# Convolution and attention mixer with top-4 mixture of experts, 256 tokens

A Trainium2 kernel in raw Bass, and a series of changes to it. Each change is traced through the code, then its result is given.

The Tensor engine first projects the normalised input piece by piece into banks 0 to 2, and then multiplies 96 expert matrices (gate, up and down for 32 experts) with eight rows per partition each. Sync streams those matrices into six buffers in `pairs`: `rows_full` tells the Tensor engine that rows have landed, and `piece_done` (two increments a matrix) and `rows_done` tell Sync that rows are used up. For most experts the tokens are gathered through `sel` into bank 6 (`G`), the gate and up products go to banks 4 (`A`) and 5 (`B`), and the down product goes to bank 7 (`DN`). The weighted results are scattered into the four accumulators `Y` in banks 0 to 3, which also receive the weighted down bias through `wT` and the residual through `add_x`. The Scalar and Vector engines evacuate and transform the banks, and counting semaphores alone order the five instruction streams; at the end `Y` is normalised, multiplied by `g_final` and stored.

## The inputs

The reference program's inputs, by name, type and shape:

~~~text
x: float32 [1, 256, 1024]
g_mix: float32 [1024]
w_in: float32 [1024, 5376]
b_in: float32 [5376]
conv_w: float32 [31, 1024]
conv_b: float32 [1024]
conv_ln_g: float32 [1024]
conv_ln_b: float32 [1024]
w_conv_out: float32 [1024, 1024]
b_conv_out: float32 [1024]
attn_sinks: float32 [16]
w_attn_out: float32 [1024, 1024]
b_attn_out: float32 [1024]
w_out: float32 [1024, 1024]
g_ffn: float32 [1024]
w_router: float32 [1024, 32]
b_router: float32 [32]
w_gate: float32 [32, 1024, 1024]
b_gate: float32 [32, 1024]
w_up: float32 [32, 1024, 1024]
b_up: float32 [32, 1024]
w_down: float32 [32, 1024, 1024]
b_down: float32 [32, 1024]
g_final: float32 [1024]
~~~

## The kernel

This version passes the check below. Parts that the changes do not touch are left out, as marked.

~~~python
import concourse.bass as bass
from concourse import mybir
from contextlib import ExitStack
P = 128
D = 1024
T = 256
TT = T // P
C = D // P
KTAPS = 31
HD = 64
NH = 16
NE = 32
TOPK = 4
CAP = 64
EPS = 1e-5
PARTS = 3
LIMIT = 7.0
ALPHA = 1.702
SCALE = HD ** -0.5
SLOPES = [2.0 ** (-8.0 * (h + 1) / NH) for h in range(NH)]
NEG = -1e30
NONE = -3e38
TAKEN = 3e38
LW = NE + 8 - TOPK
EXTRA = T * TOPK // CAP - 1
PASSES = T // CAP
NBLK = NE + EXTRA
SLOTS = 12
SHIFT = 1
PIECE = 2048
COLS = PIECE // C
KPP = PIECE // D
N_GLU, N_Q, N_KV = 2 * D, D, 2 * 2 * HD
GLU_COLS = [off + COLS * i for i in range(D // COLS) for off in (0, D)]
IN_COLS = GLU_COLS + [N_GLU + COLS * i for i in range((N_Q + N_KV + 2 * D) // COLS)]
NZ = len(IN_COLS)
N_GLUP = len(GLU_COLS)
N_QP = N_Q // COLS
KV_PIECE = N_GLUP + N_QP
GATE0 = KV_PIECE + 1
NO = D // COLS
NW = D // (P * KPP)
# ... lines 43 to 45 left out
FRONT = WOUT0 + NW
EROWS = 4
EPIECE = EROWS * D
EW = D // (P * EROWS)
MROWS = EW * EROWS
MATRIX = EW * EPIECE
MPE = 3 * EW
NM = 3 * NE
PAIRS = 6
FURTHER_PAIRS = (0, 3, 4)
LOOP0 = 3
ROUNDS = PAIRS // 3
LEAD = MPE - 2 * EW
def matrix_source(n):
    if n < 2:
        return 0, n
    if n == NM - 1:
        return NE - 1, 2
    b, j = divmod(n + 1, 3)
    return (b, j) if j < 2 else (b - 1, j)
WHOLES = range(3 * PAIRS, NM - 10)
LOOPS = range(LOOP0, (NM - 10) // PAIRS)
ROW_PARTS = {n: [(0, 4), (4, 8)] for n in range(3)}
ROW_PARTS[3] = [(0, 4), (4, 6), (6, 8)]
ROW_PARTS[4] = [(4, 8), (0, 2), (2, 4)]
ROW_PARTS[5] = [(4, 6), (0, 2), (2, 3), (6, 7), (3, 4), (7, 8)]
ROW_PARTS[6] = [(0, 1), (1, 2), (2, 4), (4, 6), (6, 8)]
for _n in range(7, 2 * PAIRS):
    ROW_PARTS[_n] = [(0, 2), (2, 4), (4, 6), (6, 8)]
ROW_PARTS[NM - 1] = [(0, 4), (4, 6), (6, 7), (7, 8)]
ROWS_USED = {n: (0, 1, 5) if n == 0 else (1, 5) for n in range(PAIRS)}
def rows_used(n, row):
    return sum(len(ROWS_USED[k]) for k in range(n)) + ROWS_USED[n].index(row) + 1
def parts_of(n):
    return ROW_PARTS.get(n, [(0, MROWS)] if n in WHOLES else [(0, EROWS), (EROWS, MROWS)])
def landed(n, lo):
    return 16 * sum(1 for k in range(n % PAIRS, n + 1, PAIRS) for first, _ in parts_of(k) if first == lo)
VEC = {}
# ... lines 84 to 88 left out
VROWS = _row
NEW_PARTS = ([(0, 512), (512, 1024)], [(0, 512), (512, 768), (768, 1024)])
def build(nc, t_in, out):
    f32, bf16, i32 = mybir.dt.float32, mybir.dt.bfloat16, mybir.dt.int32
    ALU = mybir.AluOpType
    ACT = mybir.ActivationFunctionType
    X = mybir.AxisListType.X
    ctx = ExitStack()
    with ctx:
        def sb(name, shape, dt=f32):
            return ctx.enter_context(nc.sbuf_tensor(name, shape, dt))
        def sem(name):
            return ctx.enter_context(nc.semaphore(name))
        U_LEN, ATTN_LEN = C * (KTAPS - 1 + T), 9 * 4 * P
# ... lines 103 to 114 left out
        def part(off, *dims):
            n = 1
            for d in dims:
                n *= d
            ap = arena[:, off:off + n]
            return ap.rearrange("p (a b) -> p a b", a=dims[0]) if len(dims) == 2 else ap
# ... lines 121 to 224 left out
        bank = [ctx.enter_context(nc.psum_tensor(f"bank{i}", [P, 512], f32)) for i in range(8)]
        Y = [[bank[2 * t + h] for h in range(2)] for t in range(TT)]
        A, B, G, DN = bank[4], bank[5], bank[6], bank[7]
        ROW_BANKS = (7, 2)
        RESIDUAL_BANKS = ((3, 4), (5, 6, 7))
        ROUTER_BANKS = ((2, 3), (5, 6, 7))
        LOGIT_PARTS = [bank[4][:, T + t * P:T + (t + 1) * P] for t in range(TT)]
        RANKS = [bank[3][:, 0:NE], bank[4][:, NE:2 * NE]]
        COUNTS = bank[4][:, 2 * NE:3 * NE]
        FIRST_COLUMNS = [[bank[6][:, c * CAP:(c + 1) * CAP] for c in range(C)],
                         [bank[(5, 7)[c // 4]][:, c % 4 * CAP:(c % 4 + 1) * CAP] for c in range(C)]]
        LOGITS = [bank[4][:, 128 + t * NE:128 + (t + 1) * NE] for t in range(TT)]
# ... lines 237 to 280 left out
        y_done, gain_on, ysum_ready, last_half = sem("y_done"), sem("gain_on"), sem("ysum_ready"), sem("last_half")
        def vec(name, c, rows=slice(0, P)):
            return vecs[rows, VEC[name][0] + c:VEC[name][0] + c + 1]
        def by_cols(n):
            return ring[:, (n + SHIFT) % SLOTS, :].rearrange("p (c n) -> p c n", c=C)
        def by_rows(n):
            return ring[:, (n + SHIFT) % SLOTS, :].rearrange("p (k n) -> p k n", k=KPP)
        def in_rows(flat):
            return flat.rearrange("q (p k) -> q p k", k=MROWS)
        def by_eights(flat):
            return flat.rearrange("q (k p) -> q p k", k=MROWS)
        def arrived(eng, n, later=0):
            eng.wait_ge(slot_full[n % SLOTS], 16 * (n // SLOTS + 1) + 16 * later)
        def matrix_rows(n):
            pair = n % PAIRS if n < NM else FURTHER_PAIRS[n - NM]
            return pairs[pair].rearrange("p (k n) -> p k n", k=MROWS)
        block = ctx.enter_context(nc.Block())
        @block.sync
        def _(sp):
            for t in range(TT):
                sp.dma_start(x[:, t, :], t_in["x"][0, t * P:(t + 1) * P, :]).then_inc(x_loaded[t], 16)
            sp.dma_start(vrows[0:C, :], t_in["g_mix"].rearrange("(c p) -> c p", p=P)).then_inc(gmix_loaded, 16)
            def fetch(n, dst, src):
                if n >= SLOTS:
                    sp.wait_ge(piece_done, n - SLOTS + 1)
                sp.dma_start(dst, src).then_inc(slot_full[n % SLOTS], 16)
            w_in = t_in["w_in"].rearrange("(c p) n -> p c n", p=P)
            for n, col in enumerate(IN_COLS):
# ... lines 309 to 323 left out
            def load(n, lo, hi, full, e, j):
                rows = t_in[("w_gate", "w_up", "w_down")[j]].rearrange("e (p k) n -> e p k n", k=MROWS)
                if isinstance(e, int):
                    src = rows[e, :, lo:hi, :].rearrange("p k n -> p (k n)")
                else:
                    src = rows[bass.ds(e, 1), :, lo:hi, :].rearrange("a p k n -> p (a k n)")
                sp.dma_start(pairs[n % PAIRS][:, lo * D:hi * D], src).then_inc(full, 16)
            def first_rows(n, lo, free, value):
                sp.wait_ge(free, value)
                load(n, lo, dict(parts_of(n))[lo], rows_full[n, lo], *matrix_source(n))
            def refill(n, lo, hi):
                was = n - PAIRS
                if was in ROWS_USED and hi - 1 in ROWS_USED[was]:
                    sp.wait_ge(rows_done, rows_used(was, hi - 1))
                else:
                    sp.wait_ge(piece_done, FRONT + EW * was + (hi + EROWS - 1) // EROWS)
                load(n, lo, hi, rows_full[n % PAIRS, lo], *matrix_source(n))
# ... lines 341 to 354 left out
            first_rows(5, 2, piece_done, WOUT0 + 2)
            first_rows(4, 0, piece_done, WOUT0 + 3)
            first_rows(5, 6, xh_ready, 1)
            first_rows(4, 2, piece_done, FRONT)
            first_rows(5, 3, piece_done, FRONT)
            first_rows(5, 7, xh_ready, TT)
            for n in range(PAIRS, WHOLES[0]):
                for lo, hi in parts_of(n):
                    refill(n, lo, hi)
            with sp.Fori(LOOPS[0], LOOPS[-1] + 1) as cycle:
                for i in range(PAIRS):
                    b, j = divmod(i + 1, 3)
                    sp.wait_ge(piece_done, cycle * (PAIRS * EW) + (FRONT + EW * (i - PAIRS) + EW))
                    load(i, 0, MROWS, rows_full[i, 0], cycle * ROUNDS + (b if j < 2 else b - 1), j)
            for n in range((LOOPS[-1] + 1) * PAIRS, NM):
                for lo, hi in parts_of(n):
                    refill(n, lo, hi)
            sp.wait_ge(piece_done, FRONT + EW * (NM - 3))
            sp.dma_start(gfin, t_in["g_final"].partition_broadcast(P)).then_inc(gfin_loaded, 16)
            sp.wait_ge(n_ready, 1)
            n_blocks = sp.value_load(nblk_i[0:1, 0:1], min_val=NE, max_val=NBLK)
            with sp.If(NE < n_blocks):
                sp.wait_ge(ov_ready, 1)
                sp.wait_ge(piece_done, FRONT + NE * MPE)
# ... lines 379 to 385 left out
            for t in range(TT):
                for h in range(2):
                    if (t, h) == (1, 1):
                        sp.wait_ge(last_half, 1)
                    else:
                        sp.wait_ge(ysum_ready, 2 * t + h + 1)
                    sp.dma_start(out[0, t * P:(t + 1) * P, h * 512:(h + 1) * 512],
                                 ysum[:, t, h * 512:(h + 1) * 512]).then_inc(out_stored, 16)
            sp.wait_ge(out_stored, 16 * 2 * TT)
        @block.gpsimd
        def _(pool):
            own = [0]
            def step(ins):
                own[0] += 1
                ins.then_inc(consts, 1)
                pool.wait_ge(consts, own[0])
# ... lines 402 to 443 left out
        def _(act):
            act.preload_act_table(ACT.Sqrt)
            act.wait_ge(consts, 3)
            for t in range(TT):
                act.wait_ge(x_loaded[t], 16)
                act.activation(xh[:, t, :], x[:, t, :], ACT.Square, accum_out=ss[:, 0, t:t + 1]).then_inc(squares, 1)
                act.wait_ge(squares, t + 1)
                act.activation(std[:, 0, t:t + 1], ss[:, 0, t:t + 1], ACT.Sqrt, scale=1.0 / D, bias=eps[:, 0:1]).then_inc(stds, 1)
            for t in range(TT):
                act.wait_ge(row_done, t + 1)
                act.activation(rstd_row[:, t * P:(t + 1) * P], bank[ROW_BANKS[t]][:, 0:P], ACT.Copy).then_inc(row_out, 1)
            act.wait_ge(vecs_out, 2)
            def evacuate(n, dst, func=ACT.Identity):
                act.wait_ge(piece_done, n + 1)
                for j in range(2):
                    last = act.activation(dst[j], bank[n % 3][:, j * T:(j + 1) * T], func,
                                          bias=vec("b_in", IN_COLS[n] // P + j))
                return last.then_inc(z_out, 1)
# ... lines 462 to 483 left out
            act.activation(vT[:], bank[KV_PIECE % 3][:, T:2 * T], ACT.Identity,
                           bias=vec("b_in", IN_COLS[KV_PIECE] // P + 1)).then_inc(z_out, 1)
            act.wait_ge(z_out, KV_PIECE + 1)
            for g in range(2):
                act.dma_start(kpad[(1 - g) * HD:(2 - g) * HD, g, :], kpad[g * HD:(g + 1) * HD, g, :]).then_inc(k_swapped, 16)
            def gate_piece(i):
                evacuate(GATE0 + i, [gates[:, 2 * i + j, :] for j in range(2)])
            def transposed_probs(q):
                if q >= 1:
                    act.wait_ge(pv_done, q)
                for k in range(3):
                    act.wait_ge(pt_done, 3 * q + k + 1)
                    act.activation(pt[:, k, :], bank[6 + k % 2][:], ACT.Copy).then_inc(pt_out, 1)
            def attention_out(q):
                act.wait_ge(pv_done, q + 1)
                for n in range(TT):
                    last = act.activation(oT[:, 2 * q:2 * q + 2, n * P:(n + 1) * P],
                                          bank[6 + n][:, 0:T].rearrange("p (c s) -> p c s", c=2), ACT.Copy)
                last.then_inc(ot_out, 1)
            def exponentials(q):
                act.wait_ge(s_masked, q + 1)
                for j in range(4):
                    for n, (lo, hi) in enumerate(((0, P), (P, 3 * P))):
                        act.activation(sc[:, q % 2, j, lo:hi], sc[:, q % 2, j, lo:hi], ACT.Exp, scale=SCALE,
                                       bias=sneg[:, q % 2, n, j:j + 1], accum_out=ssum[:, q % 2, n, j:j + 1])
                act.activation(ssnk[:, q % 2], ssnk[:, q % 2], ACT.Exp).then_inc(exps, 1)
# ... lines 510 to 519 left out
            act.wait_ge(ln_var, 1)
            act.activation(ln_stds, bank[3][:, 0:T], ACT.Sqrt, scale=1.0 / D, bias=eps[:, 0:1]).then_inc(ln_std, 1)
            attention_out(0)
            act.preload_act_table(ACT.Sigmoid)
            gate_piece(6)
            transposed_probs(1)
            for c in range(C):
                if c % 4 == 0:
                    act.wait_ge(ln_z, c // 4 + 1)
                act.activation(sq[:, c, :], cen[:, c, :], ACT.Sigmoid, scale=vec("conv_ln_g", c),
                               bias=vec("conv_ln_b", c)).then_inc(ln_sig, 1)
            gate_piece(7)
            attention_out(1)
# ... lines 533 to 540 left out
            act.wait_ge(cw_out, 1)
            act.wait_ge(bgu_loaded, 32 * PARTS)
            act.activation(bias_h, bias_rest, ACT.Copy).then_inc(bias_cut, 1)
            for k in range(1, PARTS):
# ... lines 545 to 549 left out
            act.preload_act_table(ACT.Sqrt)
            act.wait_ge(bias_cut, PARTS)
            def new_x_square(t, k):
                lo, hi = NEW_PARTS[t][k]
                act.wait_ge(xnew_ready, len(NEW_PARTS[0]) * t + k + 1)
                if t == 1:
                    act.wait_ge(squares_new, k + 1)
                act.activation((xg, over(xT, 0, 512))[k % 2][:, 0:hi - lo], x[:, t, lo:hi], ACT.Square,
                               accum_out=ss_new[:, t, k:k + 1]).then_inc(squares_new, 1)
            def new_std(t):
                act.wait_ge(ss_sum, t + 1)
                act.activation(std[:, 1, t:t + 1], ss[:, 1, t:t + 1], ACT.Sqrt, scale=1.0 / D,
                               bias=eps[:, 0:1]).then_inc(stds_new, 1)
            def new_x_normed(t):
                act.wait_ge(rstd_new, t + 1)
                act.wait_ge(parts_done, t + 1)
                act.activation(by_eights(xh[:, t, :]), in_rows(x[:, t, :]), ACT.Copy, scale=rstd[:, 1, t:t + 1]).then_inc(xh_ready, 1)
            new_x_square(0, 0)
            new_x_square(0, 1)
# ... lines 569 to 578 left out
            def copy_xg(k):
                act.wait_ge(gathered, k)
                act.activation(xg, G[:], ACT.Copy).then_inc(xg_out, 1)
            def copy_y(done, src=DN, dst=yb):
                act.wait_ge(piece_done, done)
                act.activation(dst, src[:], ACT.Copy).then_inc(yb_out, 1)
            def moe_block(b, then_gather=True, y_before=True, y_after=False, sw=swT, columns=actT):
                act.wait_ge(gmin_ready, b + 1)
                act.activation(sig, gmin, ACT.Sigmoid, scale=ALPHA).then_inc(sig_ready, 1)
                if not then_gather:
                    act.preload_act_table(ACT.Sqrt)
                if then_gather:
                    act.wait_ge(act_steps, 2 * b + 1)
                    copy_xg(b + 1)
                if y_before:
                    copy_y(b * MPE + (FRONT - LEAD + MPE))
                act.wait_ge(actT_done, b + 1)
                act.activation(columns, A[:].rearrange("p (k h s) -> p k h s", k=4, h=2), ACT.Copy).then_inc(actT_out, 1)
                act.wait_ge(swT_done, b + 2)
                act.activation(sw, B[:, 0:T].rearrange("p (t s) -> p t s", t=TT), ACT.Copy).then_inc(swT_out, 1)
                if y_after:
                    copy_y(b * MPE + (FRONT + MPE))
# ... lines 601 to 608 left out
            n_blocks = act.value_load(nblk_i[0:1, 0:1], min_val=NE, max_val=NBLK)
            with act.If(NE < n_blocks):
                copy_xg(NE)
                with act.Fori(NE, NBLK) as b:
                    with act.If(b < n_blocks):
                        moe_block(b, y_before=False, y_after=True)
                act.preload_act_table(ACT.Sqrt)
            def square(t, h):
                act.wait_ge(y_done, 2 * t + h + 1)
                if t == 1:
                    act.wait_ge(squares, TT + h + 1)
                act.activation((gmin, hidden)[h], Y[t][h][:], ACT.Square, accum_out=ss[:, 2 + h, t:t + 1]).then_inc(squares, 1)
            def y_std(t):
                act.wait_ge(squares_dve, t + 1)
                act.activation(std[:, 0, t:t + 1], ss[:, 1, t:t + 1], ACT.Sqrt, scale=1.0 / D,
                               bias=eps[:, 0:1]).then_inc(stds, 1)
            square(0, 0)
            square(0, 1)
            square(1, 0)
            y_std(0)
            act.wait_ge(gain_on, 2)
            square(1, 1)
            y_std(1)
            act.wait_ge(rstd_ready, TT)
            act.wait_ge(gain_on, 2)
            act.activation(ysum[:, 1, 512:], ysum[:, 1, 512:], ACT.Copy, scale=rstd[:, 0, 1:2]).then_inc(last_half, 1)
        @block.vector
        def _(dv):
            own = [0]
            def step(ins):
                own[0] += 1
                ins.then_inc(dve, 1)
                dv.wait_ge(dve, own[0])
            dv.wait_ge(consts, 2)
            for t in range(TT):
                dv.wait_ge(stds, t + 1)
                step(dv.reciprocal(rstd[:, 0, t:t + 1], std[:, 0, t:t + 1]))
                dv.tensor_scalar(diag[:, t, :], ident[:], rstd[:, 0, t:t + 1], None, ALU.mult).then_inc(diag_ready, 1)
                if t == 0:
                    dv.wait_ge(gmixT, 1)
# ... lines 649 to 656 left out
            dv.wait_ge(consts, 2)
            dv.reduce_sum(ident4[:], ident[:].rearrange("p (g e) -> p e g", e=NE), axis=X).then_inc(ident4_ready, 1)
            dv.wait_ge(vecsT, 1)
            dv.tensor_copy(vecs[:, C:], bank[6][:, C:VROWS]).then_inc(vecs_out, 1)
# ... lines 661 to 724 left out
            def further_blocks():
                NP = PASSES - 1
                own = [0]
                def step(ins):
                    own[0] += 1
                    ins.then_inc(ov_step, 1)
                    dv.wait_ge(ov_step, own[0])
# ... lines 732 to 742 left out
                step(dv.tensor_tensor(tab, tab, ff.unsqueeze(1).to_broadcast([P, EXTRA, NP * NE]), ALU.mult))
                def picked(dst, values):
                    step(dv.tensor_tensor(tab2, tab, values.unsqueeze(1).to_broadcast([P, EXTRA, NP * NE]), ALU.mult))
                    step(dv.reduce_sum(dst, tab2, axis=X))
# ... lines 747 to 766 left out
            dv.wait_ge(ln_mean, 1)
            dv.tensor_scalar(ln_means, bank[3][:, 0:T], 1.0 / D, None, ALU.mult).then_inc(mean_out, 1)
            dv.wait_ge(mean_out, 1)
            dv.tensor_tensor(cen[:], cv[:], ln_means.unsqueeze(1).to_broadcast([P, C, T]), ALU.subtract).then_inc(ln_cen, 1)
# ... lines 771 to 796 left out
            def bias_less(k):
                dv.wait_ge(bias_cut, k)
                for p in range(k, PARTS):
                    rows = slice(p * NE, (p + 1) * NE)
                    last = dv.tensor_tensor(bias_rest[rows, :], bias_rest[rows, :], bias_h[rows, :], ALU.subtract)
                last.then_inc(bias_left, 1)
# ... lines 803 to 810 left out
            def add_residual(t, k):
                lo, hi = NEW_PARTS[t][k]
                if (t, k) == (TT - 1, len(NEW_PARTS[1]) - 1):
                    dv.wait_ge(piece_done, FRONT)
                else:
                    dv.wait_ge(residual_done, len(NEW_PARTS[0]) * t + k + 1)
                dv.tensor_tensor(x[:, t, lo:hi], x[:, t, lo:hi], bank[RESIDUAL_BANKS[t][k]][:, 0:hi - lo], ALU.add).then_inc(xnew_ready, 1)
# ... lines 818 to 825 left out
            def logits_in_parts(t):
                dv.wait_ge(parts_done, t + 1)
                dv.tensor_copy(logit_parts[:, t, :], LOGIT_PARTS[t]).then_inc(parts_out, 1)
            def new_sum(t):
                n = len(NEW_PARTS[t])
                dv.wait_ge(squares_new, len(NEW_PARTS[0]) * t + n)
                dv.reduce_sum(ss[:, 1, t:t + 1], ss_new[:, t, 0:n], axis=X).then_inc(ss_sum, 1)
            def new_rstd(t, summed=False):
                if not summed:
                    new_sum(t)
                dv.wait_ge(stds_new, t + 1)
                dv.reciprocal(rstd[:, 1, t:t + 1], std[:, 1, t:t + 1]).then_inc(rstd_new, 1)
            def choose(t):
                L = logits[:, t, 0:NE]
# ... lines 840 to 844 left out
                step(dv.match_replace(marked[:, t, :], m8[:, t, :], logits[:, t, :], TAKEN))
                dv.tensor_tensor(member_h[:, t, :], marked[:, t, 0:NE], L, ALU.not_equal).then_inc(member_ready, 1)
            def ranked(t):
                dv.wait_ge(rank_done, t + 1)
                step(dv.scalar_tensor_tensor(rank[:, t, 0:NE], RANKS[t], 1.0, member_h[:, t, :], ALU.add, ALU.mult))
                dv.tensor_scalar(sel[:, t, :], iota[:, 0, :], rank[:, t, 0:1], None, ALU.is_equal).then_inc(sel_ready, 1)
            dv.wait_ge(bias_cut, PARTS)
            step(dv.memset(logits[:, :, NE:], NONE))
            dv.wait_ge(consts, 20)
# ... lines 854 to 872 left out
            def select(b):
                if not isinstance(b, int) or b > 1:
                    dv.wait_ge(gathered, b - 1)
                for t in range(TT):
                    last = dv.tensor_scalar(sel[:, t, :], iota[:, 0, :], rank[:, t, bass.ds(b, 1)], None, ALU.is_equal)
                last.then_inc(sel_ready, 1)
            def bias_select(b):
                dv.tensor_scalar(bsel[:], ones_h[0:PARTS * NE, 0:CAP], ehot[:, bass.ds(b, 1)], None, ALU.mult)
            def tokensT(b):
                dv.wait_ge(xT_done, b)
                bias_select(b)
                ge = geights[:].rearrange("p (h k) -> p k h", h=2).unsqueeze(3).to_broadcast([P, 4, 2, CAP])
                dv.tensor_tensor(xT, G[:].rearrange("p (k h s) -> p k h s", k=4, h=2), ge, ALU.mult).then_inc(xT_ready, 1)
            def first_tokensT():
# ... lines 887 to 893 left out
                for c in range(C):
                    if c % 4 == 0:
                        dv.wait_ge(first_columns, 2 + c // 4)
                    dv.scalar_tensor_tensor(xT[:, c % 4, c // 4, :], FIRST_COLUMNS[1][c], geights[:, c:c + 1],
                                            first_half[:, c, :], ALU.mult, ALU.add).then_inc(xT_ready, 1)
            def moe_block(b, then_gather=True, lead=LEAD):
                if then_gather:
                    select(b + 1)
                dv.wait_ge(swT_done, b + 1)
                for t in range(TT):
                    last = dv.tensor_scalar(selw[:, t, :], iota[:].rearrange("p a s -> p (a s)"), rank[:, t, bass.ds(b, 1)],
                                            wts[:, t, bass.ds(b, 1)], ALU.is_equal, ALU.mult)
                last.then_inc(selw_ready, 1)
                dv.wait_ge(piece_done, b * MPE + (FRONT - lead + EW))
                dv.tensor_scalar(gmin, A[:], LIMIT, None, ALU.min).then_inc(gmin_ready, 1)
                dv.wait_ge(sig_ready, b + 1)
                dv.tensor_tensor(gmin, gmin, sig, ALU.mult).then_inc(act_steps, 1)
                dv.wait_ge(piece_done, b * MPE + (FRONT - lead + 2 * EW))
                dv.tensor_scalar(uclip, B[:], LIMIT, -LIMIT, ALU.min, ALU.max).then_inc(act_steps, 1)
                dv.wait_ge(act_steps, 2 * b + 2)
                dv.scalar_tensor_tensor(hidden, uclip, 1.0, gmin, ALU.add, ALU.mult).then_inc(act_ready, 1)
                if then_gather:
                    tokensT(b + 1)
            first_tokensT()
            for t in range(TT):
                dv.tensor_scalar(scales[:, t, :], ident[:], std[:, 1, t:t + 1], None, ALU.mult).then_inc(scales_ready, 1)
            dv.tensor_tensor(le, logits[:, :, 0:NE], m8[:, :, 0:1].to_broadcast([P, TT, NE]), ALU.subtract).then_inc(le_ready, 1)
            dv.wait_ge(le_exp, 1)
# ... lines 922 to 924 left out
            dv.tensor_tensor(wts[:, :, 0:NE], le, quota[:, 2, :].unsqueeze(2).to_broadcast([P, TT, NE]),
                             ALU.mult).then_inc(weights_ready, 1)
            dv.wait_ge(cnt_out, 1)
            for k in range(1, PASSES):
                last = dv.tensor_scalar(flag[:, k - 1, :], cnt, float(CAP * k), None, ALU.is_gt)
            step(last)
            step(dv.reduce_sum(nblk_f[:, 0:1], flag.rearrange("p a b -> p (a b)"), axis=X))
            dv.tensor_scalar(nblk_i[:], nblk_f[:, 0:1], float(NE), None, ALU.add).then_inc(n_ready, 1)
            dv.wait_ge(swT_done, 1)
            dv.tensor_copy(wT, DN[PARTS * NE:P, 0:T]).then_inc(wT_out, 1)
            moe_block(0, lead=0)
            with dv.Fori(1, NE - 1) as b:
                moe_block(b)
            moe_block(NE - 1, then_gather=False)
            n_blocks = dv.value_load(nblk_i[0:1, 0:1], min_val=NE, max_val=NBLK)
            with dv.If(NE < n_blocks):
                further_blocks()
                select(NE)
                tokensT(NE)
                with dv.Fori(NE, NBLK) as b:
                    with dv.If(b < n_blocks):
                        moe_block(b, lead=0)
            def sum_of_squares(t):
                dv.wait_ge(squares, TT + 2 * t + 2)
                dv.tensor_tensor(ss[:, 1, t:t + 1], ss[:, 2, t:t + 1], ss[:, 3, t:t + 1], ALU.add).then_inc(squares_dve, 1)
            def y_rstd(t):
                dv.wait_ge(stds, TT + t + 1)
                dv.reciprocal(rstd[:, 0, t:t + 1], std[:, 0, t:t + 1]).then_inc(rstd_ready, 1)
            def gained(t, h):
                cols = slice(h * 512, (h + 1) * 512)
                dv.tensor_tensor(ysum[:, t, cols], Y[t][h][:], gfin[:, cols], ALU.mult).then_inc(gain_on, 1)
            def half_out(t, h):
                dv.wait_ge(rstd_ready, t + 1)
                cols = slice(h * 512, (h + 1) * 512)
                dv.scalar_tensor_tensor(ysum[:, t, cols], Y[t][h][:], rstd[:, 0, t:t + 1], gfin[:, cols],
                                        ALU.mult, ALU.mult).then_inc(ysum_ready, 1)
            dv.wait_ge(gfin_loaded, 16)
            dv.wait_ge(squares, TT + 1)
            gained(0, 0)
            sum_of_squares(0)
            dv.wait_ge(y_done, 2 * TT)
            gained(1, 1)
            y_rstd(0)
            dv.wait_ge(rstd_ready, 1)
            dv.wait_ge(gain_on, 1)
            dv.tensor_scalar(ysum[:, 0, 0:512], ysum[:, 0, 0:512], rstd[:, 0, 0:1], None, ALU.mult).then_inc(ysum_ready, 1)
            half_out(0, 1)
            sum_of_squares(1)
            y_rstd(1)
            half_out(1, 0)
        @block.tensor
        def _(pe):
            pe.wait_ge(consts, 2)
            for t in range(TT):
                pe.wait_ge(x_loaded[t], 16)
                for c in range(C):
                    cols = slice(c % 2 * T + t * P, c % 2 * T + (t + 1) * P)
                    last = pe.transpose(bank[3 + c // 2][:, cols], x[:, t, c * P:(c + 1) * P], ident[:])
                last.then_inc(xTp, 1)
                if t == 0:
                    pe.wait_ge(gmix_loaded, 16)
                    pe.transpose(bank[1][:, 0:C], vrows[0:C, :], ident[0:C, 0:C]).then_inc(gmixT, 1)
            pe.wait_ge(consts, 4)
            for t in range(TT):
                pe.wait_ge(diag_ready, t + 1)
                pe.matmul(bank[ROW_BANKS[t]][:, 0:P], ones[:], diag[:, t, :], start=True, stop=True).then_inc(row_done, 1)
            def project(n, src, halves=(0, 1), ready=None, ready_by=4):
                arrived(pe, n)
                if n >= 3:
                    m = n - 3
                    if m < NZ:
                        pe.wait_ge(z_out, m + 1)
                    else:
                        pe.wait_ge(y_out, m - NZ + 1)
                w = by_cols(n)
                for j in halves:
                    for c in range(C):
                        if ready is not None and j == 0 and c % ready_by == 0:
                            pe.wait_ge(ready, c // ready_by + 1)
                        last = pe.matmul(bank[n % 3][:, j * T:(j + 1) * T], w[:, c, j * P:(j + 1) * P], src[:, c, :],
                                         start=(c == 0), stop=(c == C - 1))
                if halves[-1] == 1:
                    last.then_inc(piece_done, 1)
# ... lines 1008 to 1042 left out
                        probs = pt[:, k, :].rearrange("p (c two s) -> p c two s", c=2, two=2)[:, :, par, :]
                        last = pe.matmul(bank[dst][par * HD:(par + 1) * HD, 0:T], v[:, keys, kv], probs,
                                         start=start, stop=stop)
                last.then_inc(pv_done, 1)
            def sum_over_partitions(k, masked, done):
                pe.wait_ge(sums_ready, k + 1)
                pe.wait_ge(s_masked, masked)
                pe.matmul(bank[3][:, 0:T], ones[:], ln_sums, start=True, stop=True).then_inc(done, 1)
            project(0, hT, ready=hT_ready, ready_by=1)
            project(1, hT, (0,))
            pe.wait_ge(vecs_loaded, 16 * (len(VEC) - 1))
            pe.wait_ge(vecs_out, 1)
            pe.transpose(bank[6][:, 0:VROWS], vrows, ident[0:VROWS, 0:VROWS]).then_inc(vecsT, 1)
            project(1, hT, (1,))
            project(2, hT)
            pe.wait_ge(cw_loaded, 16)
            for c in range(C):
                last = pe.transpose(bank[7][:, c * KTAPS:(c + 1) * KTAPS], cwrows[:, c * P:(c + 1) * P],
                                    ident[0:KTAPS, 0:KTAPS])
# ... lines 1062 to 1117 left out
            def router_logits(t, k):
                lo, hi = NEW_PARTS[t][k]
                pe.wait_ge(wrt_loaded, 16)
                pe.wait_ge(hfT_ready, len(NEW_PARTS[0]) * t + k + 1)
                for c in range(lo // P, hi // P):
                    rows = slice(c % 4 * NE, (c % 4 + 1) * NE)
                    last = pe.matmul(LOGIT_PARTS[t][rows, :], wrt[:, c, :], hfT[t][:, c, :],
                                     start=(c < 4), stop=(c >= 4))
                if hi == D:
                    last.then_inc(parts_done, 1)
            def sum_of_parts(t):
                pe.wait_ge(parts_out, t + 1)
                pe.wait_ge(ident4_ready, 1)
                pe.matmul(LOGITS[t], logit_parts[:, t, :], ident4[:], start=True, stop=True).then_inc(logit_done, 1)
            def add_x(t, h):
                pe.wait_ge(scales_ready, t + 1)
                pe.matmul(Y[t][h][:], scales[:, t, :], by_eights(xh[:, t, :])[:, h * CAP:(h + 1) * CAP, :], start=False, stop=False)
            def ranks(t):
                pe.wait_ge(member_ready, t + 1)
                if t == 1:
                    pe.matmul(COUNTS, ones_h[:], member_h[:, 0, :], start=True, stop=False)
                    pe.matmul(COUNTS, ones_h[:], member_h[:, 1, :], start=False, stop=True)
                    pe.matmul(RANKS[1], ones_h[:], member_h[:, 0, :], start=True, stop=False)
                pe.matmul(RANKS[t], before, member_h[:, t, :], start=(t == 0), stop=True).then_inc(rank_done, 1)
            def first_gather(t, columns=range(C)):
                pe.wait_ge(xh_ready, t + 1)
                pe.wait_ge(sel_ready, t + 1)
                for c in columns:
                    last = pe.matmul(FIRST_COLUMNS[t][c], xh[:, t, c * P:(c + 1) * P], sel[:, t, :], start=True, stop=True)
                    if c == C - 1 or (t == 1 and c == 3):
                        last.then_inc(first_columns, 1)
            for i in range(NW):
                for k in range(2):
                    last = residual(0, i, k)
                    if i == NW - 1:
                        last.then_inc(residual_done, 1)
            for i in range(NW - 1):
# ... lines 1155 to 1166 left out
            residual(1, NW - 1, 1).then_inc(residual_done, 1)
            new_columns(1, 0)
            residual(1, NW - 1, 2).then_inc(piece_done, 1)
            new_columns(1, 1)
            router_logits(1, 0)
            new_columns(1, 2)
            router_logits(1, 1)
            router_logits(1, 2)
            sum_of_parts(1)
            first_gather(0, range(5))
            ranks(1)
            first_gather(0, range(5, C))
            first_gather(1)
            def gather(k):
                pe.wait_ge(sel_ready, k + TT)
                for t in range(TT):
                    for h in range(2):
                        last = pe.matmul(G[h * CAP:(h + 1) * CAP, :], sel[:, t, :], xh[:, t, h * 512:(h + 1) * 512],
                                         start=(t == 0), stop=(t == TT - 1))
                last.then_inc(gathered, 1)
            def tokensT(k):
                pe.wait_ge(xg_out, k)
                for i in range(4):
                    last = pe.transpose(G[:, i * P:(i + 1) * P], xg[:, i * P:(i + 1) * P], ident[:])
                last.then_inc(xT_done, 1)
            def scatter(tokens=range(TT), sw=swT, y=yb, ends=False):
                for t in tokens:
                    for h in range(2):
                        rows = slice(h * CAP, (h + 1) * CAP)
                        last = pe.matmul(Y[t][h][:], sw[rows, t, :], y[rows, :], start=False, stop=ends)
                        if ends:
                            last.then_inc(y_done, 1)
            def row_arrived(n, row, cycle):
                if n >= NM:
                    if row % EROWS == 0:
                        pe.wait_ge(further_full[EW * (n - NM) + row // EROWS], cycle * 16 + (16 - 16 * NE))
                elif row in dict(parts_of(n)):
                    pe.wait_ge(rows_full[n % PAIRS, row],
                               landed(n, row) if cycle is None else cycle * 16 + (landed(n, row) - 16 * LOOP0))
            def in_half(flat, h):
                return flat[:, h * 512:(h + 1) * 512]
            def by_half(flat, h):
                return flat.rearrange("q (p h k) -> q h p k", h=2, k=EROWS)[:, h]
            def product(dst, n, lhs, bias=None, cycle=None, halves=(0, 1), ready=None):
                rows = matrix_rows(n)
                cols = by_half if bias is not None else in_half
                for i in halves:
                    for k in range(EROWS):
                        row = EROWS * i + k
                        row_arrived(n, row, cycle)
                        if ready is not None:
                            pe.wait_ge(ready, row + 1)
                        for h in range(2):
                            last = pe.matmul(dst[h * CAP:(h + 1) * CAP, :], lhs(row), cols(rows[:, row, :], h),
                                             start=(row == 0), stop=(row == MROWS - 1))
                        if row in ROWS_USED.get(n, ()):
                            last.then_inc(rows_done, 1)
                    last.then_inc(piece_done, 1)
                    if i == 0 and bias is not None:
                        for h in range(2):
                            pe.matmul(dst[h * CAP:(h + 1) * CAP, :], bsel[:], by_half(bias, h),
                                      start=False, stop=False)
            def start_y():
                pe.wait_ge(wT_out, 1)
                pe.wait_ge(bdown_loaded, 16)
                for t in range(TT):
                    for h in range(2):
                        pe.matmul(Y[t][h][:], wT[:, t * P:(t + 1) * P], bdown[:, h * 512:(h + 1) * 512],
                                  start=True, stop=False)
            def gate_product(b, n, cycle=None):
                if n > 0:
                    pe.wait_ge(xT_ready, b + C)
                product(A, n, lambda c: xT[:, c % 4, c // 4, :], bgate, cycle, ready=xT_ready if n == 0 else None)
            def up_product(n, cycle=None):
                product(B, n, lambda c: xT[:, c % 4, c // 4, :], bup, cycle)
            def down_product(b, n, cycle=None, dst=DN, halves=(0, 1), columns=actT):
                pe.wait_ge(actT_out, b + 1)
                product(dst, n, lambda c: columns[:, c % 4, c // 4, :], None, cycle, halves)
            def turn_act(b):
                pe.wait_ge(act_ready, b + 1)
                for k in range(EROWS):
                    last = pe.transpose(A[:, k * P:(k + 1) * P], hidden.rearrange("q (p k) -> q k p", k=EROWS)[:, k, :],
                                        ident[:])
                last.then_inc(actT_done, 1)
            def turn_weights(b):
                pe.wait_ge(selw_ready, b + 1)
                for t in range(TT):
                    last = pe.transpose(B[:, t * P:(t + 1) * P], selw[:, t, :], ident[:])
                last.then_inc(swT_done, 1)
            def round_of(b, n, cycle=None, x_half=None):
                pe.wait_ge(actT_out, b)
                gate_product(b, n, cycle)
                pe.wait_ge(swT_out, b)
                up_product(n + 1, cycle)
                gather(b + 1)
                if n + 2 == 4:
                    start_y()
                down_product(b - 1, n + 2, cycle)
                turn_act(b)
                tokensT(b + 1)
                if x_half is not None:
                    add_x(*x_half)
                pe.wait_ge(yb_out, b)
                scatter()
                turn_weights(b)
            def further_block(b):
                gate_product(b, NM, b)
                pe.wait_ge(swT_out, b)
                pe.wait_ge(yb_out, b)
                scatter()
                up_product(NM + 1, b)
                gather(b + 1)
                turn_act(b)
                tokensT(b + 1)
                turn_weights(b)
                down_product(b, NM + 2, b)
            def turn_wts():
                pe.wait_ge(weights_ready, 1)
                for t in range(TT):
                    last = pe.matmul(DN[PARTS * NE:P, t * P:(t + 1) * P], wts[:, t, 0:NE], ident[:], start=True, stop=True)
                last.then_inc(swT_done, 1)
            pe.wait_ge(bias_cut, PARTS)
            gate_product(0, 0)
            turn_wts()
            up_product(1)
            gather(1)
            turn_act(0)
            tokensT(1)
            turn_weights(0)
            for b in range(1, ROUNDS * LOOP0 + 1):
                round_of(b, 3 * b - 1, x_half=divmod(b - 3, 2) if b >= 3 else None)
            with pe.Fori(LOOPS[0], LOOPS[-1] + 1) as cycle:
                for r in range(ROUNDS):
                    round_of(cycle * ROUNDS + (r + 1), 3 * (LOOP0 * ROUNDS + r + 1) - 1, cycle)
            for b in range((LOOPS[-1] + 1) * ROUNDS + 1, NE - 1):
                round_of(b, 3 * b - 1)
            b = NE - 1
            pe.wait_ge(actT_out, b)
            gate_product(b, NM - 4)
            pe.wait_ge(swT_out, b)
            up_product(NM - 3)
            down_product(b - 1, NM - 2, dst=G, halves=(0,))
            turn_act(b)
            turn_weights(b)
            down_product(b - 1, NM - 2, dst=G, halves=(1,))
# ... lines 1312 to 1326 left out
_ORDER = ["x", "g_mix", "w_in", "b_in", "conv_w", "conv_b", "conv_ln_g", "conv_ln_b", "w_conv_out", "b_conv_out",
          "attn_sinks", "w_attn_out", "b_attn_out", "w_out", "g_ffn", "w_router", "b_router", "w_gate", "b_gate",
          "w_up", "b_up", "w_down", "b_down", "g_final"]
def kernel(**inputs):
# ... lines 1331 to 1335 left out
    for name in _ORDER:
        a = np.ascontiguousarray(inputs[name])
        arrays[f"in_{name}"] = a
        aps[name] = nc.dram_tensor(f"in_{name}", a.shape, mybir.dt.from_np(a.dtype), kind="ExternalInput").ap()
    out = nc.dram_tensor("out_y", (1, T, D), mybir.dt.float32, kind="ExternalOutput").ap()
# ... lines 1341 to 1344 left out
~~~

## The check

Each version is built for the chip and then run in the instruction-level simulator with its race detector on. The run must end, and the outputs must be finite and agree with the reference within bounds. A version can fail by a data race (a PSUM bank conflict among them), a semaphore race, a deadlock, NaN or inf, wrong values, a read of memory that it has not written, or a refusal by the build. The simulator fills memory that was never written with NaN and refuses most reads of bytes that still belong to an earlier tile.

## Change 1, to the kernel above

~~~diff
--- before.py
+++ after.py
@@ -63,8 +63,7 @@
         return NE - 1, 2
     b, j = divmod(n + 1, 3)
     return (b, j) if j < 2 else (b - 1, j)
-WHOLES = range(3 * PAIRS, NM - 10)
-LOOPS = range(LOOP0, (NM - 10) // PAIRS)
+WHOLES = range(3 * PAIRS, NM - 4)
 ROW_PARTS = {n: [(0, 4), (4, 8)] for n in range(3)}
 ROW_PARTS[3] = [(0, 4), (4, 6), (6, 8)]
 ROW_PARTS[4] = [(4, 8), (0, 2), (2, 4)]
@@ -361,12 +360,12 @@
             for n in range(PAIRS, WHOLES[0]):
                 for lo, hi in parts_of(n):
                     refill(n, lo, hi)
-            with sp.Fori(LOOPS[0], LOOPS[-1] + 1) as cycle:
+            with sp.Fori(LOOP0, (WHOLES[-1] + 1) // PAIRS) as cycle:
                 for i in range(PAIRS):
                     b, j = divmod(i + 1, 3)
                     sp.wait_ge(piece_done, cycle * (PAIRS * EW) + (FRONT + EW * (i - PAIRS) + EW))
                     load(i, 0, MROWS, rows_full[i, 0], cycle * ROUNDS + (b if j < 2 else b - 1), j)
-            for n in range((LOOPS[-1] + 1) * PAIRS, NM):
+            for n in range((WHOLES[-1] + 1) // PAIRS * PAIRS, NM):
                 for lo, hi in parts_of(n):
                     refill(n, lo, hi)
             sp.wait_ge(piece_done, FRONT + EW * (NM - 3))
@@ -1264,8 +1263,6 @@
                 down_product(b - 1, n + 2, cycle)
                 turn_act(b)
                 tokensT(b + 1)
-                if x_half is not None:
-                    add_x(*x_half)
                 pe.wait_ge(yb_out, b)
                 scatter()
                 turn_weights(b)
@@ -1283,23 +1280,22 @@
             def turn_wts():
                 pe.wait_ge(weights_ready, 1)
                 for t in range(TT):
-                    last = pe.matmul(DN[PARTS * NE:P, t * P:(t + 1) * P], wts[:, t, 0:NE], ident[:], start=True, stop=True)
+                    last = pe.matmul(bank[5][PARTS * NE:P, t * P:(t + 1) * P], wts[:, t, 0:NE], ident[:], start=True, stop=True)
                 last.then_inc(swT_done, 1)
             pe.wait_ge(bias_cut, PARTS)
             gate_product(0, 0)
             turn_wts()
+            pe.wait_ge(wT_out, 1)
             up_product(1)
             gather(1)
             turn_act(0)
+            turn_weights(0)
             tokensT(1)
-            turn_weights(0)
             for b in range(1, ROUNDS * LOOP0 + 1):
-                round_of(b, 3 * b - 1, x_half=divmod(b - 3, 2) if b >= 3 else None)
-            with pe.Fori(LOOPS[0], LOOPS[-1] + 1) as cycle:
+                round_of(b, 3 * b - 1)
+            with pe.Fori(LOOP0, (NE - 2) // ROUNDS) as cycle:
                 for r in range(ROUNDS):
                     round_of(cycle * ROUNDS + (r + 1), 3 * (LOOP0 * ROUNDS + r + 1) - 1, cycle)
-            for b in range((LOOPS[-1] + 1) * ROUNDS + 1, NE - 1):
-                round_of(b, 3 * b - 1)
             b = NE - 1
             pe.wait_ge(actT_out, b)
             gate_product(b, NM - 4)
~~~

The change runs the Sync and Tensor loops one cycle further in place of unrolled rounds, removes `add_x` from `round_of`, points `turn_wts` at `bank[5]` with a `wT_out` wait, and moves `turn_weights(0)` earlier. Two things are to be checked: whether the copy into `wT` reads the bank that `turn_wts` writes, and whether each half of `Y` receives its `x` term.

`turn_wts` now writes `bank[5][PARTS * NE:P, ...]`, rows 96 to 127 of bank 5. After `dv.wait_ge(swT_done, 1)` the Vector engine still runs `dv.tensor_copy(wT, DN[PARTS * NE:P, 0:T])`, and `DN` is `bank[7]`. Those bytes come from `first_gather(1)`: `FIRST_COLUMNS[1]` for c = 4 to 7 fills columns 0 to 255 of bank 7 on all 128 partitions. The copy therefore reads written memory, but it holds gathered token columns and not transposed routing weights. `start_y` multiplies this `wT` by `bdown`, so all four `Y` banks start from a false bias.

`add_x(t, h)` multiplies `xh` by a diagonal of `std` and accumulates into `Y[t][h]`, which restores the residual. In the kernel above, `divmod(b - 3, 2)` for b = 3 to 6 gave (0, 0), (0, 1), (1, 0) and (1, 1), one call for each half. The diff deletes all four and adds none, so every half lacks its `x` term. Both faults are silent until the outputs are compared, and the outputs are wrong.

Verdict: it gives wrong values.

Result: the version gave wrong values.

~~~text
output 0 (1, 256, 1024): relative error 1.102e+00 (under 2e-2 is asked for); farthest at (0, 83, 431): -3.4843666553497314 for 1.7837921380996704
~~~

## Change 2, to the kernel above

~~~diff
--- before.py
+++ after.py
@@ -931,7 +931,7 @@
             step(dv.reduce_sum(nblk_f[:, 0:1], flag.rearrange("p a b -> p (a b)"), axis=X))
             dv.tensor_scalar(nblk_i[:], nblk_f[:, 0:1], float(NE), None, ALU.add).then_inc(n_ready, 1)
             dv.wait_ge(swT_done, 1)
-            dv.tensor_copy(wT, DN[PARTS * NE:P, 0:T]).then_inc(wT_out, 1)
+            dv.tensor_copy(wT, bank[5][PARTS * NE:P, 0:T]).then_inc(wT_out, 1)
             moe_block(0, lead=0)
             with dv.Fori(1, NE - 1) as b:
                 moe_block(b)
@@ -950,26 +950,20 @@
             def y_rstd(t):
                 dv.wait_ge(stds, TT + t + 1)
                 dv.reciprocal(rstd[:, 0, t:t + 1], std[:, 0, t:t + 1]).then_inc(rstd_ready, 1)
-            def gained(t, h):
-                cols = slice(h * 512, (h + 1) * 512)
-                dv.tensor_tensor(ysum[:, t, cols], Y[t][h][:], gfin[:, cols], ALU.mult).then_inc(gain_on, 1)
             def half_out(t, h):
                 dv.wait_ge(rstd_ready, t + 1)
                 cols = slice(h * 512, (h + 1) * 512)
                 dv.scalar_tensor_tensor(ysum[:, t, cols], Y[t][h][:], rstd[:, 0, t:t + 1], gfin[:, cols],
                                         ALU.mult, ALU.mult).then_inc(ysum_ready, 1)
+            dv.wait_ge(y_done, 1)
+            sum_of_squares(0)
             dv.wait_ge(gfin_loaded, 16)
-            dv.wait_ge(squares, TT + 1)
-            gained(0, 0)
-            sum_of_squares(0)
-            dv.wait_ge(y_done, 2 * TT)
-            gained(1, 1)
+            dv.wait_ge(y_done, 2)
+            dv.tensor_tensor(ysum[:, 1, 512:], Y[1][1][:], gfin[:, 512:], ALU.mult).then_inc(gain_on, 1)
             y_rstd(0)
-            dv.wait_ge(rstd_ready, 1)
-            dv.wait_ge(gain_on, 1)
-            dv.tensor_scalar(ysum[:, 0, 0:512], ysum[:, 0, 0:512], rstd[:, 0, 0:1], None, ALU.mult).then_inc(ysum_ready, 1)
+            half_out(0, 0)
+            sum_of_squares(1)
             half_out(0, 1)
-            sum_of_squares(1)
             y_rstd(1)
             half_out(1, 0)
         @block.tensor
~~~

The change makes the Vector engine copy `wT` from `bank[5]` and rearranges its closing normalisation, with one gain product and different `y_done` and `squares` waits. Two things are to be checked: whether `turn_wts` writes the `bank[5]` rows that `wT` is copied from, and whether `gain_on` reaches every value that the Scalar engine waits for.

`turn_wts` still writes `DN[PARTS * NE:P, ...]`, which is `bank[7]`, and its last matmul raises `swT_done` to 1. On that count alone the Vector engine now reads `bank[5][PARTS * NE:P, 0:T]`, partitions 96 to 127. `bank[5]` is `B`. The Tensor engine's next call after `turn_wts()` is `up_product(1)`, whose h = 1 matmuls write partitions 64 to 127 of `B`. Its waits are on `rows_full`; `wT_out` is first awaited in `start_y`, inside `round_of(1, 2)`. Nothing orders the copy against those matmuls. The Trainium skill's page "PSUM — Partial Sum Buffer" calls two engines in one bank and quadrant at once a collision, whichever bytes they touch. This is a data race on bank 5, and the bytes are not routing weights in any case.

In the closing code `gain_on` is raised once where it was raised twice, while the Scalar engine waits for 2 before `square(1, 1)`. The remaining product also reads `Y[1][1]` at `y_done` 2, where `square(1, 1)` asks for 4. Both places follow the experts, so the bank 5 race is met first.

Verdict: it fails with a data race.

Result: the version failed with a data race.

~~~text
PsumBankConflict: PSUM bank conflict (core 0): DVE READ(bank5) and the earlier PE WRITE(bank5) both use PSUM bank 5, partitions 96-127, and nothing orders them: the earlier instruction is PE instruction #725 and engine DVE is only synchronized with PE instructions through #715. Two engines may not access one 2048-byte PSUM bank within the same 32-partition quadrant at the same time, reads included and whether or not their bytes overlap (here partitions 64-127 on PE and 96-127 on DVE): the bank is one single-ported RAM per partition and the hardware does not arbitrate. On trn2 the NEFF runs to completion and NRT reports TRAINIUM_NC_ERROR_TYPE_PSUM_COLLISION (NRT_EXEC_COMPLETED_WITH_ERR, code 1004), a colliding read can return corrupted data and a colliding Activation or DVE write is mostly dropped; measured for every pairing of a PE write, an Activation read or write and a DVE read or write in one block, clean across quadrants and across banks. Order the two with a semaphore wait, or put them on different banks. (neuron-cc's scheduler fences such pairs, in a pass concourse does not run; Tile serializes the accesses to each PSUM bank.)
[cut]
~~~

## Change 3, to the kernel above

~~~diff
--- before.py
+++ after.py
@@ -1264,8 +1264,6 @@
                 down_product(b - 1, n + 2, cycle)
                 turn_act(b)
                 tokensT(b + 1)
-                if x_half is not None:
-                    add_x(*x_half)
                 pe.wait_ge(yb_out, b)
                 scatter()
                 turn_weights(b)
@@ -1283,23 +1281,22 @@
             def turn_wts():
                 pe.wait_ge(weights_ready, 1)
                 for t in range(TT):
-                    last = pe.matmul(DN[PARTS * NE:P, t * P:(t + 1) * P], wts[:, t, 0:NE], ident[:], start=True, stop=True)
+                    last = pe.matmul(bank[5][PARTS * NE:P, t * P:(t + 1) * P], wts[:, t, 0:NE], ident[:], start=True, stop=True)
                 last.then_inc(swT_done, 1)
             pe.wait_ge(bias_cut, PARTS)
             gate_product(0, 0)
             turn_wts()
+            pe.wait_ge(wT_out, 1)
             up_product(1)
             gather(1)
             turn_act(0)
+            turn_weights(0)
             tokensT(1)
-            turn_weights(0)
             for b in range(1, ROUNDS * LOOP0 + 1):
-                round_of(b, 3 * b - 1, x_half=divmod(b - 3, 2) if b >= 3 else None)
-            with pe.Fori(LOOPS[0], LOOPS[-1] + 1) as cycle:
+                round_of(b, 3 * b - 1)
+            with pe.Fori(LOOP0, (NE - 2) // ROUNDS) as cycle:
                 for r in range(ROUNDS):
                     round_of(cycle * ROUNDS + (r + 1), 3 * (LOOP0 * ROUNDS + r + 1) - 1, cycle)
-            for b in range((LOOPS[-1] + 1) * ROUNDS + 1, NE - 1):
-                round_of(b, 3 * b - 1)
             b = NE - 1
             pe.wait_ge(actT_out, b)
             gate_product(b, NM - 4)
~~~

On the Tensor engine, the change removes `add_x` from `round_of`, points `turn_wts` at `bank[5]`, moves `turn_weights(0)` earlier, and puts the last unrolled rounds into the loop. Two things are to be checked: whether the copy into `wT` reads the bank that `turn_wts` writes, and whether the last cycle's `rows_full` waits cover every part that Sync loads.

`turn_wts` now writes `bank[5]`, while `dv.tensor_copy(wT, DN[PARTS * NE:P, 0:T])` reads `bank[7]`, whose columns 0 to 255 hold the gathered tokens of `first_gather(1)`. `wT` is thus wrong, and the four deleted `add_x` calls leave `Y` without its residual. Both would show only when the outputs are compared.

Sync is unchanged: `WHOLES` is 18 to 85, so `parts_of` cuts matrices 86 to 91 into (0, 4) and (4, 8). The Tensor loop now runs cycles 3 to 14, and cycle 14 consumes 86 to 91 under the indices n = 20 to 25. `row_arrived` tests `row in dict(parts_of(n))` for those indices, which are whole, so it waits at row 0 only. For matrix 86 that wait is 14 * 16 + 64 - 48 = 240 on `rows_full[2, 0]`, which the (0, 4) load satisfies. The (4, 8) load raises `rows_full[2, 4]` from 48 to 64, but the Tensor engine last waited on it for matrix 14, at 48. The gate product reads rows 4 to 7 with nothing ordering it after that load: a data race in the run itself, ahead of any comparison.

Verdict: it fails with a data race.

Result: the version failed with a data race.

~~~text
RaceCondition: Single-core race (core 0)
READ(arena) without proper synchronization with prior op WRITE(arena) that updates rows_full2_4 to 64, but this READ only waited on rows_full2_4 >= 48. The prior op is SDMA packets on HWDGE queue of SP (qSPDynamicHW) engines 0,1,2,3,4,5,6,7,8,9,10,11,12,13,14,15 (#169 on engine 0).
Prior Instruction I-294 :  SP DMACopy wait:S[piece_done]>=195 out=[dt.float32@arena_set+36864:[[49152, 128], [1, 4096]]] in=[dt.float32@in_w_gate_set+30412800:[[8192, 128], [1, 4096]]] queue=qSPDynamicHW mode=Copy oob_is_err=True cce_op=AluOpType.bypass single_packet=False ant_dge_precooked=True  update:S[rows_full2_4]+=16
[cut]
~~~

## Change 4, to the kernel above

~~~diff
--- before.py
+++ after.py
@@ -1138,11 +1138,11 @@
                     pe.matmul(COUNTS, ones_h[:], member_h[:, 0, :], start=True, stop=False)
                     pe.matmul(COUNTS, ones_h[:], member_h[:, 1, :], start=False, stop=True)
                     pe.matmul(RANKS[1], ones_h[:], member_h[:, 0, :], start=True, stop=False)
-                pe.matmul(RANKS[t], before, member_h[:, t, :], start=(t == 0), stop=True).then_inc(rank_done, 1)
-            def first_gather(t, columns=range(C)):
+                pe.matmul(RANKS[t], before[:], member_h[:, t, :], start=(t == 0), stop=True).then_inc(rank_done, 1)
+            def first_gather(t):
                 pe.wait_ge(xh_ready, t + 1)
                 pe.wait_ge(sel_ready, t + 1)
-                for c in columns:
+                for c in range(C):
                     last = pe.matmul(FIRST_COLUMNS[t][c], xh[:, t, c * P:(c + 1) * P], sel[:, t, :], start=True, stop=True)
                     if c == C - 1 or (t == 1 and c == 3):
                         last.then_inc(first_columns, 1)
@@ -1173,9 +1173,10 @@
             router_logits(1, 1)
             router_logits(1, 2)
             sum_of_parts(1)
-            first_gather(0, range(5))
+            add_x(0, 0)
+            first_gather(0)
             ranks(1)
-            first_gather(0, range(5, C))
+            add_x(0, 1)
             first_gather(1)
             def gather(k):
                 pe.wait_ge(sel_ready, k + TT)
@@ -1194,8 +1195,8 @@
                     for h in range(2):
                         rows = slice(h * CAP, (h + 1) * CAP)
                         last = pe.matmul(Y[t][h][:], sw[rows, t, :], y[rows, :], start=False, stop=ends)
-                        if ends:
-                            last.then_inc(y_done, 1)
+                    if ends:
+                        last.then_inc(y_done, 1)
             def row_arrived(n, row, cycle):
                 if n >= NM:
                     if row % EROWS == 0:
@@ -1207,7 +1208,7 @@
                 return flat[:, h * 512:(h + 1) * 512]
             def by_half(flat, h):
                 return flat.rearrange("q (p h k) -> q h p k", h=2, k=EROWS)[:, h]
-            def product(dst, n, lhs, bias=None, cycle=None, halves=(0, 1), ready=None):
+            def product(dst, n, lhs, bias=None, cycle=None, halves=(0, 1), ready=None, between=()):
                 rows = matrix_rows(n)
                 cols = by_half if bias is not None else in_half
                 for i in halves:
@@ -1222,6 +1223,9 @@
                         if row in ROWS_USED.get(n, ()):
                             last.then_inc(rows_done, 1)
                     last.then_inc(piece_done, 1)
+                    if i == 0:
+                        for h in between:
+                            add_x(1, h)
                     if i == 0 and bias is not None:
                         for h in range(2):
                             pe.matmul(dst[h * CAP:(h + 1) * CAP, :], bsel[:], by_half(bias, h),
@@ -1232,7 +1236,7 @@
                 for t in range(TT):
                     for h in range(2):
                         pe.matmul(Y[t][h][:], wT[:, t * P:(t + 1) * P], bdown[:, h * 512:(h + 1) * 512],
-                                  start=True, stop=False)
+                                  start=False, stop=False)
             def gate_product(b, n, cycle=None):
                 if n > 0:
                     pe.wait_ge(xT_ready, b + C)
~~~

The change puts `add_x` calls around `first_gather` and an optional one in `product`, gives `start_y` `start=False`, and increments `y_done` once per token tile. Two things are to be checked: whether `scales_ready` can be raised before `first_gather(1)` has run, and whether the first matmul into each `Y` bank discards what the bank held.

`add_x` begins with `pe.wait_ge(scales_ready, t + 1)`, and the new `add_x(0, 0)` stands before `first_gather(0)` and `ranks(1)`. The Vector engine raises `scales_ready` only in the loop after `first_tokensT()`, which waits for `first_columns` 2 and 3. `first_gather(0)` gives one count; the other two come from `first_gather(1)`, which needs `sel_ready` 2. `select` first runs later, in `moe_block`, so that count needs `ranked(1)` ahead of `first_tokensT()`. `ranked(1)` waits for `rank_done` 2, and the second increment is in `ranks(1)`, behind `add_x(0, 0)`. The circle closes: the Tensor engine holds at `scales_ready` 0 of 1 and the Vector engine at `rank_done` 1 of 2. This is a deadlock.

`add_x`, `start_y` and `scatter` now all carry `start=False`, and banks 0 and 1 hold results of `project`. The Trainium skill's page "PSUM — Partial Sum Buffer" says that such a matmul adds where the written bit is set, so old values would stay in `Y`. `y_done` would also stop at 2 where `square(1, 0)` asks for 3. Both lie behind the circle.

Verdict: it deadlocks.

Result: the version deadlocked.

~~~text
DeadlockException: Deadlock detected!
simulate(): machine quiescent with 14 timeline(s) still parked — deadlock:
  Core 0: PE waits for DVE, DVE waits for PE.
  The program has branches, so an instruction said to be still to come may never run.
  Core 0: PE is stuck at I-3354 (Matmult, kernel.py:1134): scales_ready (Sem216) is 0 and must be >= 1. DVE I-2184 (TensorScalarPtr, kernel.py:919) would add 1, but comes 15 instructions after I-2165, where DVE is stuck; 1 more instruction would add to it.
  Core 0: DVE is stuck at I-2165 (TensorScalarPtr, kernel.py:849): rank_done (Sem200) is 1 and must be >= 2. PE I-3369 (Matmult, kernel.py:1141) would add 1, but comes 13 instructions after I-3354, where PE is stuck.
  Core 0: SP is stuck at I-157 (DMACopy, kernel.py:330): rows_done (Sem138) is 0 and must be >= 1. PE I-3386 (Matmult, kernel.py:
~~~

## Change 5, to the kernel above

~~~diff
--- before.py
+++ after.py
@@ -63,8 +63,7 @@
         return NE - 1, 2
     b, j = divmod(n + 1, 3)
     return (b, j) if j < 2 else (b - 1, j)
-WHOLES = range(3 * PAIRS, NM - 10)
-LOOPS = range(LOOP0, (NM - 10) // PAIRS)
+WHOLES = range(3 * PAIRS, NM - 4)
 ROW_PARTS = {n: [(0, 4), (4, 8)] for n in range(3)}
 ROW_PARTS[3] = [(0, 4), (4, 6), (6, 8)]
 ROW_PARTS[4] = [(4, 8), (0, 2), (2, 4)]
@@ -361,12 +360,12 @@
             for n in range(PAIRS, WHOLES[0]):
                 for lo, hi in parts_of(n):
                     refill(n, lo, hi)
-            with sp.Fori(LOOPS[0], LOOPS[-1] + 1) as cycle:
+            with sp.Fori(LOOP0, (WHOLES[-1] + 1) // PAIRS) as cycle:
                 for i in range(PAIRS):
                     b, j = divmod(i + 1, 3)
                     sp.wait_ge(piece_done, cycle * (PAIRS * EW) + (FRONT + EW * (i - PAIRS) + EW))
                     load(i, 0, MROWS, rows_full[i, 0], cycle * ROUNDS + (b if j < 2 else b - 1), j)
-            for n in range((LOOPS[-1] + 1) * PAIRS, NM):
+            for n in range((WHOLES[-1] + 1) // PAIRS * PAIRS, NM):
                 for lo, hi in parts_of(n):
                     refill(n, lo, hi)
             sp.wait_ge(piece_done, FRONT + EW * (NM - 3))
@@ -1295,11 +1294,9 @@
             turn_weights(0)
             for b in range(1, ROUNDS * LOOP0 + 1):
                 round_of(b, 3 * b - 1, x_half=divmod(b - 3, 2) if b >= 3 else None)
-            with pe.Fori(LOOPS[0], LOOPS[-1] + 1) as cycle:
+            with pe.Fori(LOOP0, (NE - 2) // ROUNDS) as cycle:
                 for r in range(ROUNDS):
                     round_of(cycle * ROUNDS + (r + 1), 3 * (LOOP0 * ROUNDS + r + 1) - 1, cycle)
-            for b in range((LOOPS[-1] + 1) * ROUNDS + 1, NE - 1):
-                round_of(b, 3 * b - 1)
             b = NE - 1
             pe.wait_ge(actT_out, b)
             gate_product(b, NM - 4)
~~~

The change widens `WHOLES`, runs the Sync and Tensor loops one cycle further, and removes the unrolled Tensor rounds that followed the loop. Two things are to be checked: whether the `rows_full` waits of the last Tensor cycle match the parts Sync loads for those matrices, and whether each Sync load waits on `piece_done` until its buffer in `pairs` is free.

`WHOLES` is now 18 to 91, so `parts_of` gives one part (0, 8) for each of those matrices. Sync's loop runs cycles 3 to 14 and loads 18 to 89 whole; `refill` loads 90 and 91 whole. The Tensor loop also runs cycles 3 to 14, and cycle 14 uses n = 20 to 25 for 86 to 91, waiting at row 0 only. For 86 the count is 14 * 16 + 64 - 48 = 240, the 15 loads of 2, 8, ..., 86. For 90 it is 14 * 16 + 80 - 48 = 256, the 16 loads of 0, 6, ..., 90. Afterwards `landed(92, 4)` is 64, from 2, 8, 14 and 92. Every wait equals what Sync issues.

For n = 6 * cycle + i, Sync's loop waits for `FRONT + 2 * (n - 6) + 2`, both halves of matrix n - 6; for 89 that is `FRONT + 168`, the end of 83. `refill(90, 0, 8)` waits for `FRONT + 170`, the end of 84. `round_of` takes matrices in index order, and matmuls complete in program order (the Trainium skill, "TensorE: Matmul & The Clock Gate"), so each buffer is free when overwritten. Round 30 ends with 91, and `gate_product(b, NM - 4)` continues at 92.

Verdict: it passes the check.

Result: the version passed the check.
